# A change to a kernel

A Trainium2 kernel in raw Bass. Each change is traced through the code before it is run; then its result is given, and at the end why.

## The inputs

From the reference program:

~~~python
D_MODEL = 1024
BATCH = 1
SEQ = 512
DEPTH = 1
MIX_W = D_MODEL
HEAD_DIM = 64
ATTN_W = MIX_W // 2
N_ATTN_HEADS = ATTN_W // HEAD_DIM
N_KV_HEADS = 2
KV_W = N_KV_HEADS * HEAD_DIM
WINDOW = 128
BLOCK = 128
RET_W = MIX_W - ATTN_W
N_RET_HEADS = 4
RET_HEAD_DIM = RET_W // N_RET_HEADS
RET_CHUNK = 128
IN_W = ATTN_W + 2 * KV_W + 4 * RET_W
D_FF = 2816
CONV_WIDTH = 3
RMS_EPS = 1e-6
GN_EPS = 1e-6
MASK_VALUE = -1e30
DA_HEADS = 8
DA_V_DIM = 2 * HEAD_DIM
NSA_HEADS = 16
NSA_GROUPS = 2
NSA_HPG = NSA_HEADS // NSA_GROUPS
CMP_BLOCK = 32
CMP_STRIDE = 16
CMP_HIDDEN = 256
SLC_BLOCK = 64
SLC_TOPN = 16
WIN = 512
Q_BLOCK = 128
SLC_Q_BLOCK = 64
ROPE_THETA = 10000.0
EPS = 1e-6
NEG_INF = -1e30
FORCE_SCORE = 1e9
DA_QK_W = DA_HEADS * 2 * HEAD_DIM
DA_V_W = DA_HEADS * DA_V_DIM
NSA_Q_W = NSA_HEADS * HEAD_DIM
NSA_KV_W = NSA_GROUPS * HEAD_DIM
NSA_GATE_W = 3 * NSA_HEADS
IN_WIDTHS = (DA_QK_W, DA_QK_W, DA_V_W, NSA_Q_W) + (NSA_KV_W,) * 6 + (NSA_GATE_W, D_MODEL, D_MODEL)
def setup_inputs(seed=0):
    out = dict(first_inputs(seed))
    for name, value in second_inputs(seed + 1).items():
        if name != "x":
            out[name + "_2"] = value
    return out
def setup_inputs(seed=0):
    import zlib
    import numpy as np
    out = dict(_drawn_inputs(seed))
    spreads = {}
    factors = {'mix_post_norm': 3.039,
     'ffn_pre_norm': 3.095,
     'conv_b': 5.607,
     'ffn_post_norm': 4.585,
     'ffn1_norm_2': 4.334,
     'mix_norm_2': 2.907,
     'da_head_norm_2': 16.144,
     'cmp_pos_2': 7.091,
     'ffn2_norm_2': 4.927}
    for name, (base, spread) in spreads.items():
        noise = np.random.default_rng([zlib.crc32(name.encode()), seed]).standard_normal(out[name].shape)
        drawn = base * np.exp(spread * noise) if base else spread * noise
        out[name] = __import__('jax').numpy.asarray(drawn.astype(out[name].dtype))
    for name, factor in factors.items():
        out[name] = (out[name] * factor).astype(out[name].dtype)
    return out
~~~

## The kernel

This version passes the check below. Parts that the changes do not touch are left out, as marked.

~~~python
from contextlib import ExitStack
import numpy as np
import concourse.bass as bass
from concourse import mybir
F32 = mybir.dt.float32
F32R = mybir.dt.float32r
BF16 = mybir.dt.bfloat16
ACT = mybir.ActivationFunctionType
ALU = mybir.AluOpType
AX = mybir.AxisListType
P = 128
SEQ = 512
D = 1024
TT = SEQ // P
# ... lines 15 to 31 left out
STAGES = [
# ... lines 33 to 53 left out
    ("da", 0, [0] * 8, [16, 16, 16, 16, 16, 16, 32, 0]),
# ... lines 55 to 79 left out
CHUNK0, FREED, FILLED, N_CHUNKS = counts()
# ... lines 81 to 84 left out
def program(nc, t, out, stop=None):
# ... lines 86 to 91 left out
    with ExitStack() as ctx:
        def sb(name, shape, dt=F32):
            return ctx.enter_context(nc.sbuf_tensor(name, shape, dt))
        def sem(name):
            return ctx.enter_context(nc.semaphore(name))
# ... lines 97 to 144 left out
        def at(name, kib, shape, dt=F32):
            off = region + int(kib * K)
            size = int(np.prod(shape[1:])) * 4
            assert off + size <= limit, (name, off + size, limit)
            return nc.alloc_sbuf_tensor_at(name, shape, dt, offset=off)
# ... lines 150 to 152 left out
        gpre0 = at("gpre0", 20, [P, D])
        gpre = at("gpre", 92, [P, D])
        gpre4 = at("gpre4", 92, [P, D])
# ... lines 156 to 162 stand in the diff
        Y = at("Y", 0, [P, FT, SEQ])
        Yh = at("Yh", 44, [P, Y_SLOTS, SEQ], F32R)
        Yl = at("Yl", 52, [P, Y_SLOTS, SEQ], F32R)
# ... lines 166 to 183 left out
        decay = at("decay", 88, [P, 4, SEQ])
        STs = [at(f"STs{u}", 62 + 5 * u, [P, 1280]) for u in range(2)]
        qkd = at("qkd", 0, [P, 16, SEQ])
# ... lines 187 to 194 stand in the diff
        swp_d = at("swp_d", 64, [P, 2, SEQ])
        DSQ = [at("DSQ0", 0, [P, 2, D]), at("DSQ1", 76, [P, 2, D])]
        cw1k = at("cw1k", 16, [P, 16, 256])
# ... lines 198 to 247 left out
        ps = [ctx.enter_context(nc.psum_tensor(f"ps{b}", [P, 512], F32)) for b in range(8)]
# ... lines 249 to 262 left out
        free = [sem(f"free{b}") for b in range(8)]
        full = [sem(f"full{b}") for b in range(8)]
# ... lines 265 to 289 left out
        st_hi = sem("st_hi")
        st_zero = sem("st_zero")
        st_lo = sem("st_lo")
        k_twin = [sem(f"k_twin{u}") for u in range(2)]
# ... lines 294 to 300 stand in the diff
        ks_lo = sem("ks_lo")
        vs_hi = sem("vs_hi")
        in_c2 = sem("in_c2")
# ... lines 304 to 341 left out
        TOTAL = 32
        TWIN_AT = {CHUNK0["vda"] + 4: (0,), CHUNK0["vda"] + 7: (1,), CHUNK0["nsf"]: (2, 3), CHUNK0["nsf"] + 1: (4, 5),
                   CHUNK0["nsf"] + 2: (6, 7)}
# ... lines 345 to 357 stand in the diff
            return 8 + t - t // 9 - 1 if t % 9 and t < 27 else None
        GAIN = [gpre0, gpre, gpre, gpre, gpre4]
        BEFORE = {1: ("out1", KT), 2: ("down1", FT), 3: ("down2", FT), 4: ("out2", KT)}
# ... lines 361 to 368 stand in the diff
            return a.rearrange("p (k n) -> p k n", k=4)
        def bank_t(tt, half):
# ... lines 371 to 378 left out
        def _(sp):
# ... lines 380 to 389 left out
            def swap(stage, c, bank, use, src, dst):
                n = SWAP0[stage] + c
                sp.wait_ge(free[bank], FREED[stage][bank] + use + 1)
# ... lines 393 to 395 left out
            def swaps(m):
# ... lines 397 to 410 left out
                if m in TWIN_AT and on("da"):
# ... lines 412 to 421 left out
                if m == CHUNK0["nst"] + 2 and on("cmp"):
                    sp.wait_ge(da_fin, 1)
                    for tt in range(TT):
                        sp.dma_start(y_dram[tt], YD[:, tt, :]).then_inc(yd_out, 16)
                c = m - CHUNK0["nsa"]
                if 0 <= c < 16:
                    sp.wait_ge(free[7], FREED["nsa"][7] + c + 1)
# ... lines 429 to 444 left out
        def _(pl):
            def everywhere(v):
                return v.rearrange("(a n) -> a n", a=1).broadcast_to((P, v.shape[0]))
            def load(dst, src, s):
                pl.dma_start(dst, src).then_inc(s, 16)
            load(ident[:], t["c_ident"], in_id)
            load(gains[:], t["gains"], in_c)
            pl.wait_ge(xn_ready, 4)
# ... lines 453 to 461 left out
            if on("local"):
                pl.wait_ge(roped, 8)
                load(cos[:], t["c_cos_n"], in_rope)
                load(sin[:], t["c_sin_n"], in_rope)
                pl.wait_ge(l_prob, 8)
                load(gpost[:], everywhere(t["mix_post"]), in_post)
            if on("ret"):
                def gated(h):
                    one = slice(h * P, (h + 1) * P)
                    pl.wait_ge(free[4 + h % 2], FREED["ret"][4 + h % 2] + h // 2 + 1)
                    pool.tensor_tensor(CAT[:, :, one], CAT[:, :, one], sg[:, :, one], ALU.mult).then_inc(cat_ret, 1)
                for b in (1, 3, 5, 7):
                    pl.wait_ge(free[b], FREED["ret"][b])
# ... lines 475 to 477 left out
            if on("out1"):
                pl.wait_ge(post_used, 1)
                load(gpost[:], everywhere(t["ffn_post"]), in_post)
            for i in (2, 3):
                pl.wait_ge(xn_ready, 4 * i)
                load(gpre[:], everywhere(t["g_pre"][i]), in_gain)
            if on("da"):
                def qk_low(it, head):
# ... lines 486 to 492 stand in the diff
                        pool.tensor_copy(Kh[own, u, m, :], k[own, :])
                        pool.drain().then_inc(k_hi, 1)
                    for m in range(2):
                        own = slice(HD * m, HD * m + HD)
                        pool.drain()
                        pool.tensor_tensor(Kl[own, u, m, :], k[own, :], Kh[own, u, m, :], ALU.subtract).then_inc(st_lo, 1)
                    q = qkd[:, span(it, 2, head, 1), :].rearrange("p a n -> p (a n)")
                    for m in range(2):
                        own, other = slice(HD * m, HD * m + HD), slice(HD * (1 - m), HD * (1 - m) + HD)
# ... lines 502 to 514 stand in the diff
                    for u in range(2):
                        last = pool.memset(Kl[other, u, m, :].bitcast(F32), 0.0)
# ... lines 517 to 527 stand in the diff
                    load(cw1k[:].rearrange("p j n -> p (j n)"), t["cw1"][0], in_cw)
                pl.wait_ge(full[6], FILLED["da"][6] + TOTAL)
                load(cos[:], t["c_cos_n"], in_rope)
                load(sin[:], t["c_sin_n"], in_rope)
            if on("cmp"):
                def inputs(kv):
                    pl.wait_ge(free[7], FREED["nsf"][7] + kv + 1)
# ... lines 535 to 544 left out
                pl.wait_ge(in_pos, 16)
# ... lines 546 to 549 left out
            if on("nsa"):
                def queries(h):
# ... lines 552 to 557 left out
                    pool.tensor_tensor(QSn[other, u, :], x, QSn[own, u, :], ALU.subtract).then_inc(staged, 1)
                    pool.drain()
                def weigh(s):
                    pl.wait_ge(u_gate, s + 1)
# ... lines 562 to 565 left out
                pl.wait_ge(roped, 27)
                pl.wait_ge(full[1], FILLED["cmp"][1] + 1)
# ... lines 568 to 570 left out
                for s in range(32):
# ... lines 572 to 574 left out
                    if s % 2 == 0 and h < 16:
                        if h % 2 == 0:
                            pl.wait_ge(roped, 26 + h // 2 + 1)
                        pl.wait_ge(full[2], FILLED["nsa"][2] + s + 2)
                        queries(h)
                pl.wait_ge(full[6], FILLED["nsa"][6] + 16)
                for u in range(2):
                    pl.wait_ge(g_out[u], 16 * 8)
                for j in range(4):
                    pl.dma_start(ring[:, j, :], g_dram[8 + j]).then_inc(g_in[j], 16)
                pl.wait_ge(free[6], FREED["nsa"][6] + 16)
                for tt in range(TT):
                    pl.dma_start(YD[:, tt, :], y_dram[tt]).then_inc(yd_in, 16)
                load(gpost[:], everywhere(t["final"]), in_post)
                load(gpre4[:], everywhere(t["g_pre"][4]), in_gain)
                for j in range(4, 16):
                    c = j - 4
                    stage, c = ("pns", c) if c < 8 else ("pda", c - 8)
                    pl.wait_ge(free[c % 4], FREED[stage][c % 4] + c // 4 + 1)
                    pl.dma_start(ring[:, j % 4, :], g_dram[(8 + j) % 16]).then_inc(g_in[j % 4], 16)
        @block.tensor
        def _(pe):
            def weights(k, it=0):
                pe.wait_ge(w_lo, it * 4 + (k + 1))
                return k % SLOTS
            def three(dst, a_hi, a_lo, b_hi, b_lo, start, stop):
                tensor.matmul(dst, a_hi, b_hi, start=start, stop=False)
                tensor.matmul(dst, a_hi, b_lo, start=False, stop=False)
                return tensor.matmul(dst, a_lo, b_hi, start=False, stop=stop)
            def bank_free(stage, b, k=0):
                at_least(pe, free[b], k + FREED[stage][b])
            def gemm_f(stage, c, bank, it=0, per=1, k0=0):
                s = weights(CHUNK0[stage] + c, it)
                bank_free(stage, bank, it * per + k0)
                for k in range(KT):
                    a = slice(k * P, (k + 1) * P)
                    last = three(ps[bank][:], Wh[:, s, a], Wl[:, s, a], HTh[:, k, :], HTl[:, k, :], k == 0, k == KT - 1)
                last.then_inc(w_used, 1)
            def gemm_half(stage, c, half):
                s = weights(CHUNK0[stage] + c)
                bank_free(stage, c)
                for b in range(4 * half, 4 * half + 4):
                    pe.wait_ge(free[b], FREED[stage][b])
                q = slice(half * 256, half * 256 + 256)
                for k in range(KT):
                    a = slice(k * P, (k + 1) * P)
                    last = three(ps[c][:, q], Wh[:, s, a], Wl[:, s, a], HTh[:, k, q], HTl[:, k, q], k == 0, k == KT - 1)
                if half:
                    last.then_inc(w_used, 1)
            def first_half(i, stage):
# ... lines 625 to 636 left out
                for b in range(4):
                    pe.wait_ge(free[b], FREED[stage][b])
                for k in range(KT):
                    tensor.matmul(dst, Wh[:, s, k * P:(k + 1) * P], HTl[:, k, q], start=False, stop=k == KT - 1)
            def chunk_t(stage, c, lh, ll, first, final, it=0, tiles=range(TT), last_part=True):
                s = weights(CHUNK0[stage] + c, it)
                for tt in tiles:
                    q = slice(tt * P, (tt + 1) * P)
                    for half in range(2):
# ... lines 646 to 649 left out
                        last = three(ps[b][:], lh[:, q], ll[:, q], Wh[:, s, n], Wl[:, s, n], first, final)
# ... lines 651 to 657 left out
            def tail(stage, n, lhs, tt, halves=(0, 1)):
                q = slice(tt * P, (tt + 1) * P)
                for half in halves:
                    b = bank_t(tt, half)
                    h = slice(half * 512, (half + 1) * 512)
                    for c in range(n - TAIL, n):
# ... lines 664 to 667 left out
                        last = three(ps[b][:], lh[:, q], ll[:, q], Wh[:, s, h], Wl[:, s, h], False, c == n - 1)
# ... lines 669 to 672 left out
            def turn_tile(i, tt):
                pe.wait_ge(xn_ready, 4 * i + tt + 1)
                for half in range(2):
# ... lines 676 to 680 left out
                    last.then_inc(full[b], 1)
# ... lines 682 to 716 left out
            def down(stage):
                i = int(stage[-1]) - 1
                for c in range(FT - TAIL):
# ... lines 720 to 729 stand in the diff
                    b = b2 + m
                    bank_free("da", b, t // 2)
                    dst = ps[b][:, 0:w]
                    tensor.matmul(dst, Qst[:, u, m, q], Kh[:, u, m, 0:w], start=True, stop=False)
                    tensor.matmul(dst, Qst[:, u, m, q], Kl[:, u, m, 0:w], start=False, stop=False)
                    tensor.matmul(ps[b][:, w - P:w], identb[:], causal, start=False, stop=True).then_inc(full[b], 1)
            def turn(t):
                pe.wait_ge(a_ready, t + 1)
                b = 4 + t % 2
                bank_free("da", b, t // 2)
                for j in range(width(t) // P):
# ... lines 741 to 756 stand in the diff
                    c, k = n // 8, n % 8
                    w = weights(CHUNK0["nsf"] + c)
                    if k == 0:
                        bank_free("nsf", 7, c)
                    q = slice(k * P, (k + 1) * P)
                    last = three(ps[7][:], Wh[:, w, q], Wl[:, w, q], HTh[:, k, :], HTl[:, k, :], k == 0, k == KT - 1)
                    if k == KT - 1:
                        last.then_inc(w_used, 1)
            def nst_tile(c, tt):
# ... lines 766 to 769 left out
                for j, k in enumerate(range(c * VG_K, min(c * VG_K + VG_K, KT))):
                    n = slice(j * VG_W, (j + 1) * VG_W)
                    last = three(ps[tt][:, 0:VG_W], HTh[:, k, q], HTl[:, k, q], Wh[:, s, n], Wl[:, s, n], k == 0, k == KT - 1)
                if tt == TT - 1:
                    last.then_inc(w_used, 1)
            def attention():
# ... lines 776 to 778 left out
                for t in range(TOTAL):
                    if exists(t - 2):
                        values(t - 2)
                    if exists(t + 2):
# ... lines 783 to 786 left out
                    if t == TOTAL - 3:
                        nst_tile(0, 0)
                        nst_tile(0, 1)
                    if t == TOTAL - 2:
                        nst_tile(0, 2)
                        nst_tile(0, 3)
                    if t == TOTAL - 1:
                        nst_tile(1, 0)
                        nst_tile(1, 1)
                values(TOTAL - 2)
                nst_tile(1, 2)
                nst_tile(1, 3)
                values(TOTAL - 1)
# ... lines 800 to 812 left out
            if on("local"):
                def local_scores(h):
                    kv = h // 4
                    for b, o, p, i in LOCAL:
# ... lines 817 to 825 left out
                        if i % 2:
                            last.then_inc(full[b], 1)
                def local_turn(h):
# ... lines 829 to 833 left out
                    for n in range(2):
# ... lines 835 to 840 left out
                        last.then_inc(full[2 + n], 1)
                def local_values(h):
                    b = 4 + h % 2
                    bank_free("local", b, h // 2)
                    for kb in (0, 2, 1, 3):
                        if kb % 2 == 0:
                            pe.wait_ge(free[2 + kb // 2], FREED["local"][2 + kb // 2] + h + 1)
# ... lines 848 to 853 left out
                    last.then_inc(full[b], 1)
# ... lines 855 to 858 left out
                def values_turn():
                    pe.wait_ge(free[1], FREED["kva"][1] + 1)
# ... lines 861 to 863 left out
                    last.then_inc(full[2], 1)
# ... lines 865 to 892 left out
            if on("ret"):
                ret = "ret"
                pe.wait_ge(roped, 8)
                def ret_scores(h):
                    for c in range(4):
                        bank_free(ret, c, h)
                        tensor.matmul(ps[c][:, 0:SEQ - c * P], qkr[:, 4 + h, c * P:(c + 1) * P], qkr[:, h, c * P:],
                                      start=True, stop=True).then_inc(full[c], 1)
                def ret_values(h):
                    u = h % 2
                    bank_free(ret, 4 + u, h // 2)
                    for i in range(4):
                        for c in range(i + 1):
                            if i == c:
                                pe.wait_ge(free[c], FREED[ret][c] + h + 1)
# ... lines 908 to 910 left out
                    last.then_inc(full[4 + u], 1)
                def ret_turn(h):
# ... lines 913 to 917 left out
                    last.then_inc(full[b], 1)
                ret_scores(0)
                ret_scores(1)
                for b in range(8):
                    pe.wait_ge(free[b], FREED[ret][b])
# ... lines 923 to 940 left out
                for b in (6, 7):
                    pe.wait_ge(free[b], FREED["cat"][b] + 2)
# ... lines 943 to 965 left out
            if on("cmp"):
                def cmp_hidden(kv):
# ... lines 968 to 978 left out
                    last.then_inc(full[kv], 1)
                def cmp_keys():
                    pe.wait_ge(free[0], FREED["cmp"][0] + 1)
# ... lines 982 to 985 left out
                    last.then_inc(full[0], 1)
                def cmp_vals():
# ... lines 988 to 993 left out
                    last.then_inc(full[1], 1)
                def cmp_scores(g):
                    if g == 0:
                        pe.wait_ge(free[0], FREED["cmp"][0] + 2)
# ... lines 998 to 1032 left out
            if on("nsa"):
                def unit_scores(s):
# ... lines 1035 to 1038 left out
                    for i, b, o in UNIT:
# ... lines 1040 to 1046 left out
                        if i != 2:
                            last.then_inc(full[b], 1)
                def unit_turn(s):
# ... lines 1050 to 1057 left out
                    last.then_inc(full[3], 1)
# ... lines 1059 to 1061 left out
                    turned(ps[4][:, 384:512], 3, 3).then_inc(full[4], 1)
                    bank_free("nsa", 5, s)
                    turned(ps[5][:, 0:128], 2, 2)
                    turned(ps[5][:, 128:256], 3, 2).then_inc(full[5], 1)
                def unit_values(s):
# ... lines 1067 to 1069 left out
                    if m == 0:
                        bank_free("nsa", b, h)
                        if h == 0:
                            pe.wait_ge(free[1], FREED["cmp"][1] + 2)
                        if h % 8 == 0:
                            for n in range(2):
                                pe.wait_ge(free[2 + g + n], FREED["cmpa"][2 + g + n] + TURN_USE[g][n] + 1)
                        tensor.matmul(ps[b][:], vcz[:, g, a, :], CAh[:, g, f, :], start=True, stop=False)
                        tensor.matmul(ps[b][:], vcz[:, g, a, :], CAl[:, g, f, :], start=False, stop=False)
                    for k, o in ((0, 0), (1, 512), (3, 896), (2, 1024)):
                        if k == 0:
                            pe.wait_ge(free[3], FREED["nsa"][3] + s + 1)
                        elif k == 1:
                            pe.wait_ge(free[4], FREED["nsa"][4] + s + 1)
                        elif k == 2:
                            pe.wait_ge(free[5], FREED["nsa"][5] + s + 1)
# ... lines 1086 to 1089 left out
                    if m == 1:
                        last.then_inc(full[b], 1)
# ... lines 1092 to 1102 left out
                pe.wait_ge(free[7], FREED["rope_q"][7] + 4)
# ... lines 1104 to 1117 left out
            if on("pns"):
                def y_turn(r):
                    if r == 0:
                        pe.wait_ge(yd_norm, TT)
                    for k in range(4 * r, 4 * r + 4):
# ... lines 1123 to 1126 left out
                        last.then_inc(full[b], 1)
# ... lines 1128 to 1145 left out
                for b in range(4, 8):
                    pe.wait_ge(free[b], FREED["ydat"][b] + 2)
# ... lines 1148 to 1157 left out
        def _(ac):
            def split(k, it=0):
# ... lines 1160 to 1163 left out
                scalar.copy(Wh[:, s, :], raw[:, s, :]).then_inc(w_hi, 1)
            def chunk_done(stage, c, it=0):
                ac.wait_ge(w_used, it * 4 + (CHUNK0[stage] + c + 1))
            def filled(stage, b, k=0):
                ac.wait_ge(full[b], k + (FILLED[stage][b] + 1))
# ... lines 1169 to 1177 left out
            def to_ht(stage, dst, gain=None):
                for k in range(KT):
                    filled(stage, k)
                    if gain is None:
                        scalar.copy(dst[:, k, :], ps[k][:]).then_inc(ht_hi, 1)
                    else:
                        scalar.activation(dst[:, k, :], ps[k][:], ACT.Copy, scale=gain(k)).then_inc(ht_hi, 1)
# ... lines 1185 to 1193 left out
            def high_tile(i, tt):
                q = slice(tt * P, (tt + 1) * P)
                for half in range(2):
                    b = bank_t(tt, half)
                    filled(NORMS[i], b)
                    scalar.copy(HTh[:, 4 * half:4 * half + 4, q], four(ps[b][:])).then_inc(ht_hi, 1)
# ... lines 1200 to 1234 left out
            def rope(stage, rounds, dst, tile0, factor=1.0):
                for n in range(4 * rounds):
                    split(CHUNK0[stage] + n + LEAD)
                    chunk_done(stage, n)
                    scalar.activation(dst[:, tile0 + n, :], ps[n % 4][:], ACT.Copy, scale=factor).then_inc(free[n % 4], 1)
# ... lines 1240 to 1248 left out
            def up_conv(stage, i):
                for n in range(2 * FT):
                    c, it = n % 4, n // 4
# ... lines 1252 to 1259 left out
                    if c % 2:
                        ac.wait_ge(free[c - 1], it + (FREED[stage][c - 1] + 1))
                        scalar.activation(GU[:, c // 2, :], U[:, c - 1, :], ACT.Gelu_apprx_tanh).then_inc(g_ready, 1)
            def up_swiglu(stage, i):
                for n in range(2 * FT):
                    c, it = n % 4, n // 4
# ... lines 1266 to 1268 left out
                    if c % 2 == 0:
                        at_least(ac, free[c + 1], it + FREED[stage][c + 1])
                        chunk_done(stage, n)
                        scalar.activation(GU[:, c // 2, :], ps[c][:], ACT.Silu).then_inc(free[c], 1)
            def first_high(stage, i):
                if i == 1:
                    ac.wait_ge(y_ready, Y_LEAD + 2)
                else:
                    ac.wait_ge(free[1], FREED[stage][1] + 2)
                    ac.wait_ge(free[3], FREED[stage][3] + 1)
                for k in range(Y_LEAD):
                    scalar.copy(Yh[:, k, :], Y[:, k, :]).then_inc(y_hi, 1)
            def down(stage, i):
                if i == 1:
                    ac.wait_ge(y_ready, FT + 2)
                else:
                    for b in (1, 3):
                        ac.wait_ge(free[b], FREED[stage][b])
                for c in range(FT - TAIL + 1):
                    k = c + Y_LEAD
                    at_least(ac, w_used, CHUNK0[stage] + k - Y_SLOTS + 1)
                    scalar.copy(Yh[:, k % Y_SLOTS, :], Y[:, k, :]).then_inc(y_hi, 1)
                    split(CHUNK0[stage] + c + LEAD)
            def exps(t):
                w = width(t)
                u = t % 2
                for m in range(2):
                    b = 2 * u + m
# ... lines 1297 to 1311 stand in the diff
                if c >= 2:
                    ac.wait_ge(st_lo, qk_parts((4, 7)[c - 2]) + 4)
                dst = kcv[:, c, :] if c < 2 else kraw[:, c - 2, :]
# ... lines 1315 to 1328 stand in the diff
                    if t % 4 == 2 and head < 8:
# ... lines 1330 to 1337 stand in the diff
                da_out(TOTAL - 1)
            def q_high(head, m):
                u = head % 2
                own = slice(HD * m, HD * m + HD)
                scalar.copy(Qst[own, u, m, :], qkd[own, head, :]).then_inc(st_hi, 1)
# ... lines 1343 to 1353 stand in the diff
            squares(0, 0)
            squares(0, 1)
            split(0)
# ... lines 1357 to 1366 left out
            for c in range(4):
                split(CHUNK0["qa"] + c + LEAD)
                chunk_done("qa", c)
                for m in range(2):
                    own = slice(HD * m, HD * m + HD)
                    last = scalar.activation(qa[c // 2][own, 2 * (c % 2) + m, :], ps[c][own, :], ACT.Copy, scale=HD ** -0.5)
# ... lines 1373 to 1375 left out
            for kv in range(2):
                for half in range(2):
                    last = scalar.copy(kah[64 * half:64 * half + 64, kv, :], ps[0][64 * kv:64 * kv + 64, :])
# ... lines 1379 to 1381 left out
            scalar.copy(vaT[:], ps[1][:]).then_inc(free[1], 1)
            ac.wait_ge(boot2, 1)
            scalar.activation(lam_e[:], lam_s[:], ACT.Exp).then_inc(boot3, 1)
            if on("local"):
                def rope_out(c):
# ... lines 1387 to 1389 left out
                    scalar.copy(qkr[:, c, :], ps[6 + c % 2][:]).then_inc(free[6 + c % 2], 1)
# ... lines 1391 to 1402 left out
                def local_high(h):
                    filled("local", 2, h)
                    if h:
                        ac.wait_ge(full[4 + (h - 1) % 2], FILLED["local"][4 + (h - 1) % 2] + (h - 1) // 2 + 1)
                    scalar.copy(ALh[:, 0:512], ps[2][:]).then_inc(l_hi, 1)
                    filled("local", 3, h)
                    scalar.copy(ALh[:, 512:896], ps[3][:, 0:384]).then_inc(l_hi, 1)
                def local_low_rows(h):
# ... lines 1411 to 1414 left out
                    scalar.copy(llo[HD:P, :], ps[b][HD:P, :]).then_inc(l_low, 1)
                rope_out(0)
                filled("va", 2, 0)
                scalar.copy(vhla[:, :, :, 0:HD], ps[2][:].rearrange("p (t g d) -> p t g d", t=TT, g=2)).then_inc(qk_hi, 1)
# ... lines 1419 to 1431 left out
            if on("vg"):
                splits_t("vg", 4)
                ac.wait_ge(l_done, 8)
                for c in range(4, KT - 1):
                    k = c - 4
                    chunk_done("vg", k)
                    scalar.copy(HTh[:, k, :], CATT[:, k, :]).then_inc(ht_hi, 1)
                    split(CHUNK0["vg"] + c + LEAD)
                chunk_done("vg", 3)
                scalar.copy(HTh[:, 3, :], CATT[:, 3, :]).then_inc(ht_hi, 1)
# ... lines 1442 to 1445 left out
            if on("ret"):
# ... lines 1447 to 1449 left out
                def ret_high(h):
                    filled("cat", 6 + h % 2, h // 2)
                    scalar.copy(HTh[:, 4 + h, :], ps[6 + h % 2][:]).then_inc(ht_hi, 1)
# ... lines 1453 to 1472 left out
            if on("vda"):
                for c in range(7):
                    split(CHUNK0["vda"] + c + LEAD)
                    if c == 3 and on("da"):
                        ac.wait_ge(roped, 24)
                        qk_high(0)
                    if c == 4 and on("da"):
                        qk_high(1)
                for tt in range(TT):
                    bank_done("vda", tt, 1)
                    scalar.copy(vd[:, tt, 512:], ps[bank_t(tt, 1)][:]).then_inc(free[bank_t(tt, 1)], 1)
            if on("da"):
                attention()
            if on("nsf"):
                scalar.drain().then_inc(da_fin, 1)
                for n in range(2):
                    scalar.activation(DSQ[n][:], YD[:, 2 * n:2 * n + 2, :], ACT.Square).then_inc(da_sq, 1)
                split(CHUNK0["nst"] + LEAD)
            if on("nst"):
                chunk_done("nst", 2)
                for tt in range(TT):
                    for m in range(2):
                        scalar.copy(vhl[m][:, tt, :, 0:HD], ps[tt][:, m * P:(m + 1) * P].rearrange("p (g d) -> p g d", g=2))
# ... lines 1496 to 1503 left out
            if on("cmp"):
# ... lines 1505 to 1515 left out
                def query(c):
                    chunk_done("rope_q", c)
                    scalar.activation(qn(c), ps[6 + c % 2][:], ACT.Copy, scale=HD ** -0.5).then_inc(free[6 + c % 2], 1)
# ... lines 1519 to 1521 left out
                def cmp_high(g):
                    for f in range(2):
                        filled("cmpa", 2 + g + f, TURN_USE[g][f])
                        scalar.copy(CAh[:, g, f, :], ps[2 + g + f][:]).then_inc(ca_hi, 1)
                for c in range(8):
                    query(c)
                    split(CHUNK0["rope_q"] + c + LEAD)
                    if c == 2:
# ... lines 1530 to 1532 left out
                        scalar.copy(ksh[:].rearrange("p a g n -> p (a g n)"), ksw[:].rearrange("p a g n -> p (a g n)")).then_inc(ks_hi, 1)
# ... lines 1534 to 1546 left out
            if on("nsa"):
# ... lines 1548 to 1555 left out
                def unit_high(s):
                    filled("nsa", 3, s)
                    scalar.copy(AUh[:, 0:512], ps[3][:]).then_inc(u_hi, 1)
                    filled("nsa", 4, s)
                    scalar.copy(AUh[:, 512:1024], ps[4][:]).then_inc(u_hi, 1)
                    filled("nsa", 5, s)
                    scalar.copy(AUh[:, 1024:1280], ps[5][:, 0:256]).then_inc(u_hi, 1)
                def head_low(h):
                    filled("nsa", 6, h)
                    if h:
                        ac.wait_ge(free[6], FREED["nsa"][6] + h)
                    scalar.copy(olo[HD:P, :], ps[6][HD:P, :]).then_inc(o_low, 1)
# ... lines 1568 to 1582 left out
            if on("pns"):
# ... lines 1584 to 1586 left out
                def da_high(r):
                    for k in range(4 * r, 4 * r + 4):
                        filled("ydat", 4 + k % 4, r)
                        scalar.activation(HT2h[:, k, :], ps[4 + k % 4][:], ACT.Copy, scale=gains[:, 5, k:k + 1]).then_inc(ht_hi, 1)
                chunk_done("nsa", 15)
                for k in range(KT):
                    if k == KT - 1:
                        head_low(15)
                        ac.wait_ge(free[6], FREED["nsa"][6] + 16)
                    scalar.copy(HTh[:, k, :], qnr(k)).then_inc(yn_hi, 1)
# ... lines 1597 to 1603 left out
                for c in range(8):
                    split(CHUNK0["pda"] + c + LEAD)
                    sigmoid(8 + c)
                    if c:
                        ac.wait_ge(mt_f, c)
                        scalar.copy(HTh[:, c - 1, :], mrg_tile(c - 1)).then_inc(mt_hi, 1)
                ac.wait_ge(mt_f, 8)
                scalar.copy(HTh[:, 7, :], mrg_tile(7)).then_inc(mt_hi, 1)
# ... lines 1612 to 1618 left out
        def _(ve):
            def split(k, it=0):
# ... lines 1621 to 1624 left out
                vector.tensor_tensor(Wl[:, s, :], raw[:, s, :], Wh[:, s, :], ALU.subtract).then_inc(w_lo, 1)
            def chunk_done(stage, c, it=0):
                ve.wait_ge(w_used, it * 4 + (CHUNK0[stage] + c + 1))
            def filled(stage, b, k=0):
                ve.wait_ge(full[b], k + (FILLED[stage][b] + 1))
# ... lines 1630 to 1638 left out
            def to_ht(stage, hi, lo, gain=None):
                for k in range(KT):
                    ve.wait_ge(ht_hi, 8 * HT_STAGES.index(stage) + k + 1)
                    if gain is None:
                        vector.tensor_tensor(lo[:, k, :], ps[k][:], hi[:, k, :], ALU.subtract).then_inc(free[k], 1)
                    else:
                        vector.scalar_tensor_tensor(out=lo[:, k, :], in0=ps[k][:], scalar=gain(k), in1=hi[:, k, :],
                                                    op0=ALU.mult, op1=ALU.subtract).then_inc(free[k], 1)
# ... lines 1647 to 1657 left out
            def low_tile(i, tt):
                q = slice(tt * P, (tt + 1) * P)
                for half in range(2):
                    b = bank_t(tt, half)
                    ve.wait_ge(ht_hi, 8 * HT_STAGES.index(NORMS[i]) + b + 1)
                    vector.tensor_tensor(HTl[:, 4 * half:4 * half + 4, q], four(ps[b][:]), HTh[:, 4 * half:4 * half + 4, q],
                                         ALU.subtract).then_inc(free[b], 1)
# ... lines 1665 to 1757 left out
            def up_swiglu(stage, i):
                for n in range(2 * FT):
                    c, it = n % 4, n // 4
# ... lines 1761 to 1763 left out
                    if c % 2:
                        ve.wait_ge(free[c - 1], it + (FREED[stage][c - 1] + 1))
                        chunk_done(stage, n)
                        vector.tensor_tensor(Y[:, n // 2, :], ps[c][:], GU[:, c // 2, :], ALU.mult).then_inc(free[c], 1)
            def y_low(i, k):
                ve.wait_ge(y_hi, FT * (i - 1) + k + 1)
                vector.tensor_tensor(Yl[:, k % Y_SLOTS, :], Y[:, k, :], Yh[:, k % Y_SLOTS, :], ALU.subtract).then_inc(y_lo, 1)
# ... lines 1771 to 1778 left out
            def maxima(t):
                w = width(t)
                u = t % 2
                for m in range(2):
                    filled("da", 2 * u + m, t // 2)
                    vector.tensor_reduce(nmx[:, u, m:m + 1], ps[2 * u + m][:, 0:w], AX.X, ALU.max, negate=True).then_inc(mx_done, 1)
            def combine(t):
                w = width(t)
                u, v = t % 2, t % 4
                for m in range(2):
                    ve.wait_ge(free[2 * u + m], t // 2 + (FREED["da"][2 * u + m] + 1))
                vector.reciprocal(rr[:, t % STEPS, :], rs[:, u, :])
                vector.drain()
                vector.tensor_scalar(gg[:, v, 0:1], rs[:, u, 0:1], nlam[:], rr[:, t % STEPS, 1:2], ALU.mult, ALU.mult)
# ... lines 1793 to 1815 stand in the diff
            vector.drain().then_inc(boot, 1)
            normed(0, 0)
            normed(0, 1)
# ... lines 1819 to 1830 left out
            for c in range(4):
                split(CHUNK0["qa"] + c + LEAD)
                ve.wait_ge(qk_hi, c + 1)
                for m in range(2):
                    own, other = slice(HD * m, HD * m + HD), slice(HD * (1 - m), HD * (1 - m) + HD)
                    head = qa[c // 2][:, 2 * (c % 2) + m, :]
                    last = vector.scalar_tensor_tensor(out=head[other, :], in0=ps[c][own, :], scalar=HD ** -0.5, in1=head[own, :],
                                                       op0=ALU.mult, op1=ALU.subtract)
# ... lines 1839 to 1841 left out
            for kv in range(2):
                for half in range(2):
                    last = vector.tensor_tensor(kal[64 * half:64 * half + 64, kv, :], ps[0][64 * kv:64 * kv + 64, :],
                                                kah[64 * kv:64 * kv + 64, kv, :], ALU.subtract)
# ... lines 1846 to 1857 left out
            vector.tensor_tensor(nlam[:], lam_e[:, 1:2], lam_e[:, 0:1], ALU.subtract)
            vector.drain()
            vector.tensor_scalar(nlam[:], nlam[:], LAM_INIT, None, ALU.subtract)
            if on("local"):
# ... lines 1862 to 1875 left out
                def local_gate(h):
                    u = h % 2
                    for b in range(2):
                        ve.wait_ge(free[b], FREED["local"][b] + h + 1)
# ... lines 1880 to 1887 left out
                def local_low(h):
                    ve.wait_ge(l_hi, 2 * h + 1)
                    vector.tensor_tensor(ALl[:, 0:512], ps[2][:], ALh[:, 0:512], ALU.subtract).then_inc(free[2], 1)
                    ve.wait_ge(l_hi, 2 * h + 2)
                    vector.tensor_tensor(ALl[:, 512:896], ps[3][:, 0:384], ALh[:, 512:896], ALU.subtract).then_inc(free[3], 1)
# ... lines 1893 to 1900 left out
                vector.tensor_tensor(vhla[:, :, :, HD:P], ps[2][:].rearrange("p (t g d) -> p t g d", t=TT, g=2), vhla[:, :, :, 0:HD],
                                     ALU.subtract).then_inc(free[2], 1)
# ... lines 1903 to 1927 left out
            if on("vg"):
                splits_t("vg", 5)
                for c in range(5, KT):
# ... lines 1931 to 1933 left out
                    vector.tensor_tensor(HTl[:, k, :], CATT[:, k, :], HTh[:, k, :], ALU.subtract).then_inc(ct_lo, 1)
# ... lines 1935 to 1939 left out
            if on("ret"):
# ... lines 1941 to 1956 left out
                def ret_norm(h):
# ... lines 1958 to 1960 left out
                    for i in range(4):
                        n = 4 * h + i
                        last = vector.tensor_scalar(CAT[:, i, h * P:(h + 1) * P], ps[4 + h % 2][:, i * P:(i + 1) * P], mv[:, n, 0:1],
                                                    grs[:, n:n + 1], ALU.subtract, ALU.mult)
                    last.then_inc(free[4 + h % 2], 1)
                def ret_low(h):
                    ve.wait_ge(ht_hi, 8 * HT_STAGES.index("cat") + 4 + h + 1)
                    vector.tensor_tensor(HTl[:, 4 + h, :], ps[6 + h % 2][:], HTh[:, 4 + h, :], ALU.subtract).then_inc(free[6 + h % 2], 1)
# ... lines 1969 to 1971 left out
                vector.tensor_tensor(HTl[:, 3, :], CATT[:, 3, :], HTh[:, 3, :], ALU.subtract).then_inc(ct_lo, 1)
# ... lines 1973 to 1999 left out
            if on("vda"):
                splits_t("vda", 7)
                for tt in range(TT):
                    bank_done("vda", tt, 0)
                    vector.tensor_copy(vd[:, tt, 0:512], ps[bank_t(tt, 0)][:]).then_inc(free[bank_t(tt, 0)], 1)
# ... lines 2005 to 2039 left out
            if on("cmp"):
                def wide(a):
                    return a.rearrange("p (n a) -> p n a", a=1).broadcast_to((P, 32, N_CMP))
                def spread_hidden():
                    ve.wait_ge(free[1], FREED["cmp"][1] + 1)
# ... lines 2045 to 2071 left out
                def cmp_weigh(g):
                    s_ = CS[g][:, :, 0:N_CMP]
                    by_tile = lambda a: a.rearrange("p (i h) -> p i h", i=TT)
# ... lines 2075 to 2261 left out
    def add_f(w, c0, width=P):
# ... lines 2263 to 2342 left out
~~~

## The check

Each version is built for the chip and then run in the instruction-level simulator with its race detector on. The run must end, and the outputs must be finite and agree with the reference within bounds. A version can fail by a data race, a semaphore race, a deadlock, NaN or inf, wrong values, a read of memory that it has not written, or a refusal by the build. The simulator fills memory that was never written with NaN and refuses most reads of bytes that still belong to an earlier tile.

## Change 1, to the kernel above

~~~diff
--- before.py
+++ after.py
@@ -156,7 +156,6 @@
         cos = at("cos", -4, [P, SEQ])
         sin = at("sin", -2, [P, SEQ])
         kal = at("kal", -8, [P, 2, SEQ], F32R)
-        Vst = at("Vst", -8, [P, 2, 2, SEQ], F32R)
         vhl = [at("vhl0", -8, [P, TT, 2, P], F32R), at("vhl1", 92, [P, TT, 2, P], F32R)]
         vcz = at("vcz", 4, [P, 2, 4, P], F32R)
         XN = at("XN", 0, [P, TT, D])
@@ -187,8 +186,7 @@
         vd = at("vd", 48, [P, TT, D])
         YD = at("YD", 48, [P, TT, D])
         Pb2 = at("Pb2", 64, [P, 2, 2, SEQ])
-        ATdh = at("ATdh", 72, [P, 2, 1, SEQ], F32R)
-        ATdl = at("ATdl", 76, [P, 2, 1, SEQ], F32R)
+        ATd = at("ATd", 72, [P, 2, SEQ])
         Qst = at("Qst", 32, [P, 2, 2, SEQ], F32R)
         Kh = at("Kh", 40, [P, 2, 2, SEQ], F32R)
         Kl = at("Kl", 80, [P, 2, 2, SEQ], F32R)
@@ -294,7 +292,6 @@
         k_hi = sem("k_hi")
         mx_done = sem("mx_done")
         a_ready = sem("a_ready")
-        at_hi = sem("at_hi")
         qk_hi = sem("qk_hi")
         ks_f = sem("ks_f")
         ks_hi = sem("ks_hi")
@@ -345,13 +342,9 @@
         HIGH_AT = (2, 6, 10, 18, 26)
         LOW_AT = (6, 10, 14, 22, 31)
         def qk_parts(head):
-            return (0, 4)[head] if head < 2 else 5 * head - 1
-        def v_parts(head):
-            return min(9 + 5 * head, 40)
+            return 4 * head
         def q_parts(head):
-            return (0, 2)[head] if head < 2 else 3 * head - 1
-        def v_casts(head):
-            return min(5 + 3 * head, 24)
+            return 2 * head
         def nsf_ends(t):
             return t // 9 if t % 9 == 0 and t // 9 < 4 else None
         def nsf_step(t):
@@ -361,8 +354,10 @@
         AFTER = ["qa", "up1", "up2", "rope_dq", "up3"]
         def exists(t):
             return 0 <= t < TOTAL
+        def tile_of(t):
+            return 3 - t % 4
         def width(t):
-            return (t % 4 + 1) * P
+            return (tile_of(t) + 1) * P
         def span(it, scale, const, size):
             return slice(it * scale + const, it * scale + const + size)
         def four(a):
@@ -486,7 +481,7 @@
                     u = head % 2
                     k = qkd[:, span(it, 2, 8 + head, 1), :].rearrange("p a n -> p (a n)")
                     if head >= 2:
-                        pl.wait_ge(at_hi, 4 * (head - 2) + 3)
+                        pl.wait_ge(full[4], FILLED["da"][4] + 2 * (head - 2) + 2)
                     for m in range(2):
                         own = slice(HD * m, HD * m + HD)
                         pool.drain()
@@ -502,13 +497,6 @@
                         pool.drain()
                         pl.wait_ge(st_hi, q_parts(head) + m + 1)
                         pool.tensor_tensor(Qst[other, u, m, :], q[own, :], Qst[own, u, m, :], ALU.subtract).then_inc(st_lo, 1)
-                def v_low(it, head):
-                    u = head % 2
-                    pool.drain()
-                    pl.wait_ge(st_hi, v_casts(head))
-                    by_tile = lambda a: a.rearrange("p (t n) -> p t n", t=TT)
-                    pool.tensor_tensor(by_tile(Vst[:, u, 1, :]), vd[:, :, span(it, 2 * P, head * P, P)],
-                                       by_tile(Vst[:, u, 0, :]), ALU.subtract).then_inc(st_lo, 1)
                 pl.wait_ge(roped, 8 + 16)
                 for m in range(2):
                     other = slice(HD * (1 - m), HD * (1 - m) + HD)
@@ -517,11 +505,8 @@
                 last.then_inc(st_zero, 1)
                 qk_low(0, 0)
                 qk_low(0, 1)
-                v_low(0, 0)
                 for head in range(2, 8):
                     qk_low(0, head)
-                    v_low(0, head - 1)
-                v_low(0, 7)
                 if on("cmp"):
                     pool.drain()
                     load(posT[:], t["posT"], in_pos)
@@ -720,10 +705,10 @@
                     pe.wait_ge(y_lo, FT * i + c + 1)
                     chunk_t(stage, c, *y_lhs(c), c == 0, False, tiles=(2, 3, 0, 1) if c == 0 else range(TT))
             def scores(t):
-                i, u, b2 = t % 4, t // 4 % 2, 2 * (t % 2)
+                i, u, b2 = tile_of(t), t // 4 % 2, 2 * (t % 2)
                 w = width(t)
                 q = slice(i * P, (i + 1) * P)
-                if i == 0:
+                if t % 4 == 0:
                     pe.wait_ge(st_lo, qk_parts(t // 4) + 4)
                     pe.wait_ge(k_twin[u], 32 * (t // 8) + 32)
                 for m in range(2):
@@ -741,16 +726,14 @@
                     last = tensor.transpose(ps[b][:, j * P:(j + 1) * P], Pb2[:, t % 2, 0, j * P:(j + 1) * P], ident[:])
                 last.then_inc(full[b], 1)
             def values(t):
-                u, n = t % 2, t % 4 + 1
+                u, n = t % 2, tile_of(t) + 1
                 b = 6
                 bank_free("da", b, t)
-                if t % 4 == 0:
-                    pe.wait_ge(st_lo, v_parts(t // 4))
+                head = t // 4
                 bank_free("da", 4 + u, t // 2 + 1)
                 for j in range(n):
-                    a = slice(j * P, (j + 1) * P)
-                    last = three(ps[b][:, 0:P], ATdh[:, u, 0, a], ATdl[:, u, 0, a], Vst[:, t // 4 % 2, 0, a], Vst[:, t // 4 % 2, 1, a],
-                                 j == 0, j == n - 1)
+                    last = tensor.matmul(ps[b][:, 0:P], ATd[:, u, j * P:(j + 1) * P], vd[:, j, head * P:(head + 1) * P],
+                                         start=j == 0, stop=j == n - 1)
                 last.then_inc(full[b], 1)
             def nsf_steps(a, b):
                 for n in range(a, b):
@@ -1297,15 +1280,15 @@
                     ac.wait_ge(mx_done, 2 * t + m + 1)
                     scalar.activation(Pb2[:, u, m, 0:w], ps[b][:, 0:w], ACT.Exp, bias=nmx[:, u, m:m + 1],
                                       accum_out=rs[:, u, m:m + 1]).then_inc(free[b], 1)
-            def high(t):
+            def turned_out(t):
                 w = width(t)
                 u = t % 2
                 filled("da", 4 + u, t // 2)
                 at_least(ac, full[6], FILLED["da"][6] + t - 1)
-                scalar.copy(ATdh[:, u, 0, 0:w], ps[4 + u][:, 0:w]).then_inc(at_hi, 1)
+                scalar.copy(ATd[:, u, 0:w], ps[4 + u][:, 0:w]).then_inc(free[4 + u], 1)
             def da_out(t):
                 filled("da", 6, t)
-                scalar.activation(YD[:, t % 4, span(0, 2 * P, t // 4 * P, P)], ps[6][:, 0:P], ACT.Copy,
+                scalar.activation(YD[:, tile_of(t), span(0, 2 * P, t // 4 * P, P)], ps[6][:, 0:P], ACT.Copy,
                                   scale=rr[:, t % STEPS, 0:1]).then_inc(free[6], 1)
             def nsf_out(c):
                 chunk_done("nsf", c)
@@ -1315,14 +1298,13 @@
                 scalar.copy(dst, ps[7][:]).then_inc(free[7], 1)
             def attention():
                 exps(0)
-                v_high(0)
                 exps(1)
                 for t in range(TOTAL):
                     if nsf_ends(t) is not None:
                         nsf_out(nsf_ends(t))
                     if exists(t - 2):
                         da_out(t - 2)
-                    high(t)
+                    turned_out(t)
                     head = t // 4 + 2
                     if exists(t + 2):
                         exps(t + 2)
@@ -1330,8 +1312,6 @@
                         q_high(head, 0)
                     if t % 4 == 3 and head < 8:
                         q_high(head, 1)
-                    if t % 4 == 0 and t:
-                        v_high(t // 4)
                     if t in HIGH_AT:
                         split(CHUNK0["vda"] + 7 + HIGH_AT.index(t) + LEAD)
                 da_out(TOTAL - 2)
@@ -1343,11 +1323,6 @@
             def qk_high(head):
                 q_high(head, 0)
                 q_high(head, 1)
-            def v_high(head):
-                u = head % 2
-                if head == 0:
-                    ac.wait_ge(free[6], FREED["da"][6])
-                scalar.copy(Vst[:, u, 0, :].rearrange("p (t n) -> p t n", t=TT), vd[:, :, head * P:head * P + P]).then_inc(st_hi, 1)
             ac.wait_ge(boot, 1)
             scalar.activation(std[:, 0:1], eps[:], ACT.Sqrt)
             scalar.drain()
@@ -1793,23 +1768,15 @@
                 vector.drain()
                 vector.scalar_tensor_tensor(out=Pb2[:, u, 0, 0:w], in0=Pb2[:, u, 1, 0:w], scalar=gg[:, v, 0:1], in1=Pb2[:, u, 0, 0:w],
                                             op0=ALU.mult, op1=ALU.add).then_inc(a_ready, 1)
-            def low(t):
-                w = width(t)
-                u = t % 2
-                ve.wait_ge(at_hi, t + 1)
-                vector.tensor_tensor(ATdl[:, u, 0, 0:w], ps[4 + u][:, 0:w], ATdh[:, u, 0, 0:w], ALU.subtract).then_inc(free[4 + u], 1)
             def attention():
                 maxima(0)
                 maxima(1)
                 for t in range(TOTAL):
                     combine(t)
-                    if exists(t - 1):
-                        low(t - 1)
                     if exists(t + 2):
                         maxima(t + 2)
                     if t in LOW_AT:
                         split(CHUNK0["vda"] + 7 + LOW_AT.index(t) + LEAD)
-                low(TOTAL - 1)
             vector.memset(eps[:], EPS)
             vector.drain().then_inc(y_ready, 1)
             vector.drain().then_inc(y_ready, 1)
~~~

### Trace

1. The diff in order.
- `Vst` (8 KiB at -8) goes.
- `ATdh`/`ATdl` (72, 76) become one F32 `ATd`, [P, 2, 512], at 72.
- Semaphore `at_hi` goes.
- `qk_parts` becomes 4*head and `q_parts` 2*head; `v_parts` and `v_casts` go.
- `tile_of(t) = 3 - t % 4` is added; `width` uses it.
- Pool: the `head >= 2` wait moves from `at_hi` to `full[4]`; `v_low` and its calls go.
- PE: `scores` uses `tile_of`; `values` multiplies `ATd` by `vd` in F32 and drops the `st_lo` wait.
- ACT: `high` becomes `turned_out`, which increments `free[4 + u]`; `da_out` writes `YD[:, tile_of(t)]`; `v_high` goes.
- DVE: `low` goes.

2. Addresses. `ATd` is 2*512*4 = 4096 bytes, 72 to 76 KiB, exactly the old `ATdh`. Pb2 ends at 72 and Kl starts at 80. No new bytes are claimed.

3. `vd` and `YD` both start at 48 KiB with shape [P, TT, D], so they are the same bytes. Previously V was copied to `Vst`; now `values` reads `vd` directly while `da_out` writes `YD`. Does an output overwrite V still needed?
- t=0: tile 3, n=4, reads `vd[:, 0..3, 0:128]`. `da_out(0)` waits `filled("da", 6, 0)`, then writes `YD[:, 3, 0:128]`.
- t=1: tile 2, n=3, reads j=0..2; row 3 is no longer read. `da_out(1)` writes row 2.
- t=3: tile 0, n=1, reads j=0, then row 0 is written.
- t=4: head 1, columns 128:256, untouched so far.
- t=31: head 7, tile 0, reads j=0 at columns 896:1024, then writes row 0.
Each write follows the last reader of its row, and the matmul's own increment of `full[6]` orders it. The reversed tile order is what makes the alias sound.

4. Who wrote `vd` before PE reads it? DVE writes columns 0:512 and ACT 512:1024. The old gate was `ac.wait_ge(free[6], FREED["da"][6])` in `v_high`. Now `values(0)` has `bank_free("da", 6, 0)`, a PE wait for the same value, raised by DVE's last copy if bank 6 is tile 3 half 0, as the removed wait also assumed; the body of `bank_t` is left out. A second path exists: `turn(0)` waits `a_ready` from DVE, whose `combine(0)` is queued after the `vd` copies, and the Trainium skill's PSUM page calls the VectorE queue strict FIFO with increments firing on completion. For ACT's half, `free[4]` from `turned_out(0)` comes after the ACT copies on its queue. Ordered.

5. Counters on `st_hi`. ACT issues `q_high` for heads 0,0,1,1, then heads 2 to 7 at t=2,3,6,7,...,22,23. Head h, part m is increment 2h+m+1, and Pool waits `q_parts(head) + m + 1`, the same. For h=7, m=1: 16 of 16. On `st_lo`, each `qk_low` gives two K and two Q increments: 4 per head. `scores` at t=0 waits 4, at t=16 waits 20, at t=28 waits 32; the total is 32. `nsf_out(3)` waits qk_parts(7)+4 = 32, reached. No other `st_lo` increment remains in the printed lines.

6. Pool's K overwrite. For head 2 it waits `full[4]` at FILLED+2, which is turn(2); old `at_hi >= 3` meant high(2), itself gated on that same turn(2). For head 7: FILLED+12, turn(22), against high(22). Could scores(3), which still reads `Kh[:, 0]`, be outstanding? Scores run two tiles ahead of the turns in the loop (the exact lines inside it are left out), so scores(4) precedes turn(2), and matmuls complete in program order per the Trainium skill's TensorE page. The new wait is equivalent.

7. Bank 4/5 and `ATd` handshakes. `turned_out(t)` waits turn(t) through `filled("da", 4 + u, t // 2)`, and `full[6]` at FILLED+t-1. For t=2 that is values(0) done, the last reader of slot 0. `values(t)` waits `free[4 + u]` at FREED+t//2+1: t=0 gives 1, t=31 gives 16 on bank 5. One increment per t, 16 per bank, matches the `da` row of `STAGES`. ACT is now the only reader of those banks in `da`, and turn(t+2) waits `free`. No collision.

8. Removing `low` takes DVE's wait on ACT. Does anything get overwritten early? `combine(n)` waits `free` from `exps(n)`, which ACT issues in iteration n-2, after `da_out(n-4)` and `turned_out(n-2)`. So `rr[n % STEPS]` is safe for STEPS of four or more, the same bound as before since the old `low(n-2)` ahead of `combine(n)` gave `da_out(n-4)` too. `exps(t+2)` overwrites Pb2 after `turned_out(t)` saw turn(t). `nmx` is rewritten by `maxima(t+2)` after `combine(t)`.

9. Removing `v_low(0, 7)` lets `load(posT)` and `load(cw1k)` start earlier: the last Pool wait is now `st_hi` 16 (ACT t=23) instead of 24 (t=28). `cw1k` covers 16 to 32 KiB, which is `qkd` tiles 8 to 15, the K heads; their printed readers are Pool's own `qk_low` copies and subtracts, all earlier, with `pool.drain()` between. Where `posT` lies is left out. Its old load also ran while tiles 28 to 31 were live, so Pb2, ATd, Qst, Kh, vd cannot be under it unless the old version raced.

10. Cycles. PE iteration t needs `turned_out(t-2)`, `da_out(t-3)` and `exps(t)`, all in ACT iteration t-1 or sooner. ACT iteration t needs values(t-2) and turn(t), both in PE iteration t; turn(t) needs `combine(t)`, whose own waits are only for `exps(t)`. Head h's scores sit in PE iteration 4h-2, while its Q and K parts depend on t=4h-6 and 4h-5. No cycle.

11. Values. Widths at t=0..3 are 512, 384, 256, 128; the causal block at `w - P:w` is the diagonal of tile i; `maxima`, `exps`, `combine`, `turn` and the j loop share the width, so no unwritten column is read. Both matmul operands are F32 with `start=j == 0`, legal and no less precise than the three-term split. The `rr` scale stays indexed by t.

12. Weighing: the riskiest new access is `vd` read under `YD` writes, closed by descending tiles and `filled("da", 6, t)`. The earlier `posT` load is the only residue resting on an unseen address. The forecast is that the run ends with matching outputs.

Verdict before the run: it passes the check (chance of passing: 86 in 100).

### Result

The version passed the check. It also gave the right result on a Trainium2 chip.

## Why change 1 passed

A near version read memory that it had not written, or went out of bounds:

~~~text
RuntimeError: Attempt to read data for sbuf tensor vd_88 (id: 86) accessed memory that's potentially conflicting with
  - YD_89 (line 149, 
~~~

From that version to this one:

~~~diff
--- before.py
+++ after.py
@@ -355,6 +355,8 @@
         def exists(t):
             return 0 <= t < TOTAL
+        def tile_of(t):
+            return 3 - t % 4
         def width(t):
-            return (t % 4 + 1) * P
+            return (tile_of(t) + 1) * P
         def span(it, scale, const, size):
             return slice(it * scale + const, it * scale + const + size)
@@ -704,8 +706,8 @@
                     chunk_t(stage, c, *y_lhs(c), c == 0, False, tiles=(2, 3, 0, 1) if c == 0 else range(TT))
             def scores(t):
-                i, u, b2 = t % 4, t // 4 % 2, 2 * (t % 2)
+                i, u, b2 = tile_of(t), t // 4 % 2, 2 * (t % 2)
                 w = width(t)
                 q = slice(i * P, (i + 1) * P)
-                if i == 0:
+                if t % 4 == 0:
                     pe.wait_ge(st_lo, qk_parts(t // 4) + 4)
                     pe.wait_ge(k_twin[u], 32 * (t // 8) + 32)
@@ -725,5 +727,5 @@
                 last.then_inc(full[b], 1)
             def values(t):
-                u, n = t % 2, t % 4 + 1
+                u, n = t % 2, tile_of(t) + 1
                 b = 6
                 bank_free("da", b, t)
@@ -1287,5 +1289,5 @@
             def da_out(t):
                 filled("da", 6, t)
-                scalar.activation(YD[:, t % 4, span(0, 2 * P, t // 4 * P, P)], ps[6][:, 0:P], ACT.Copy,
+                scalar.activation(YD[:, tile_of(t), span(0, 2 * P, t // 4 * P, P)], ps[6][:, 0:P], ACT.Copy,
                                   scale=rr[:, t % STEPS, 0:1]).then_inc(free[6], 1)
             def nsf_out(c):
~~~

The easiest place to break is the alias: `vd` and `YD` are both `[P, TT, D]` at 48 KiB, and change 1 drops the copy in `Vst`, so `values(t)` reads V from the bytes that `da_out(t)` writes. `return 3 - t % 4` keeps it right. Within a head, t=0 reads rows 0 to 3 and then row 3 is written; t=1 reads rows 0 to 2 and then row 2 is written; t=3 reads row 0 and then it is written. Another head uses other columns. `filled("da", 6, t)` puts each write after the matmuls that read the row.

The near version still counts upwards with `t % 4`. There `da_out(0)` writes `YD[:, 0, 0:128]`, and `values(1)` has to wait for that write, since `bank_free("da", 6, 1)` waits for its increment of `free[6]`. Then it reads `vd[:, 0, 0:128]`, which holds output. The message names `vd_88` read against `YD_89`; it does not name the instructions, so that pair is likely. The waits order the write before the read, so no extra wait would help; the order of the tiles decides.

The rule comes from the code (the shared offset) and from the message. On a chip the near version would read outputs as V on every schedule (not run).

The trace in hindsight. The forecast was right. Step 3 decided it: it found the shared bytes of `vd` and `YD`, ran t=0, 1, 3, 4 and 31, and named the reversed tile order as what makes the alias sound, which the near version's message bears out. No step that decides the result fails, but one inference in step 9 is too wide. The old load of `posT` followed `v_high(7)`, which ACT issues after `exps(30)`, so the scores of head 6 were done and slot 0 of `Qst` and `Kh` was no longer read; the old version shows only that `posT` is not under slot 1. In the new version slot 0 can still be read at the load, since ACT has only reached t=23. Recounted: `st_hi` ends at 16, `st_lo` at 32, bank 4's wait for head 7 is FILLED+12 at turn(22), and banks 4 and 5 get 16 increments each. Step 4 rested partly on the left-out `bank_t`, step 6 on the left-out loop lines and step 9 on the unseen place of `posT`. The pass in the simulator and the right result on the chip settle the doubt about the earlier `posT` load for the runs made.

To carry over. When a change removes a staged copy so that an input is read directly from bytes shared with the output, list for each step which rows are still to be read after that step's write; extra waits do not help if the loop visits the rows in the wrong order and the later read already has to wait for that write.
